# A change to a kernel

A Trainium2 kernel in Tile. Each change is traced through the code before it is run; then its result is given, and at the end why.

## The inputs

From the reference program:

~~~python
D_MODEL = 1024
BATCH = 1
SEQ = 1024
DEPTH = 1
CHUNK = 64
D_MIX = D_MODEL
SSD_WIDTH = D_MIX // 2
ATTN_WIDTH = D_MIX - SSD_WIDTH
SSD_HEAD_DIM = 64
SSD_HEADS = SSD_WIDTH // SSD_HEAD_DIM
SSD_GROUPS = 2
SSD_HPG = SSD_HEADS // SSD_GROUPS
SSD_STATE = 128
SSD_CONV = 4
SSD_CHUNK = CHUNK
XBC_DIM = SSD_WIDTH + 2 * SSD_GROUPS * SSD_STATE
ATTN_HEAD_DIM = 64
ATTN_HEADS = ATTN_WIDTH // ATTN_HEAD_DIM
LEFT_CHUNKS = 8
BAND = (LEFT_CHUNKS + 1) * CHUNK
MAX_REL = 128
N_REL = 2 * MAX_REL + 1
FFN_DIM = 2816
FFN_CONV = 3
ADA_DIM = 6 * D_MODEL
IN_SIZES = (SSD_WIDTH, XBC_DIM, SSD_HEADS, ATTN_WIDTH, ATTN_WIDTH, ATTN_WIDTH)
IN_DIM = sum(IN_SIZES)
IN_SPLITS = [int(v) for v in np.cumsum(IN_SIZES)[:-1]]
EPS = 1e-6
kernel_name = "hymba_ssd_chunkattn_convffn_adaln"
_drawn_inputs = setup_inputs
def setup_inputs(seed: int = 0) -> dict:
    key = jax.random.key(seed)
    ks = jax.random.split(key, 24)
    f32 = jnp.float32
    nrm = lambda k, shape, sc: jax.random.normal(k, shape, f32) * sc
    u = jax.random.uniform(ks[10], (DEPTH, SSD_HEADS), f32)
    dt0 = jnp.exp(u * (jnp.log(0.1) - jnp.log(0.001)) + jnp.log(0.001))
    return {
        "x": nrm(ks[0], (BATCH, SEQ, D_MODEL), 1.0),
        "c": nrm(ks[1], (BATCH, D_MODEL), 1.0),
        "norm_mix_w": 1.0 + nrm(ks[2], (DEPTH, D_MODEL), 0.05),
        "w_ada": nrm(ks[3], (DEPTH, D_MODEL, ADA_DIM), 0.02),
        "b_ada": nrm(ks[4], (DEPTH, ADA_DIM), 0.02),
        "w_in": nrm(ks[5], (DEPTH, D_MODEL, IN_DIM), D_MODEL ** -0.5),
        "ssd_conv_w": nrm(ks[6], (DEPTH, SSD_CONV, XBC_DIM), SSD_CONV ** -0.5),
        "ssd_conv_b": nrm(ks[7], (DEPTH, XBC_DIM), 0.02),
        "dt_bias": dt0 + jnp.log(-jnp.expm1(-dt0)),
        "a_log": jnp.log(jax.random.uniform(ks[8], (DEPTH, SSD_HEADS), f32, 1.0, 16.0)),
        "d_skip": 1.0 + nrm(ks[9], (DEPTH, SSD_HEADS), 0.1),
        "ssd_norm_w": 1.0 + nrm(ks[11], (DEPTH, SSD_WIDTH), 0.05),
        "rel_bias": nrm(ks[12], (DEPTH, ATTN_HEADS, N_REL), 0.5),
        "w_out": nrm(ks[13], (DEPTH, D_MIX, D_MODEL), D_MIX ** -0.5),
        "norm_ffn_w": 1.0 + nrm(ks[14], (DEPTH, D_MODEL), 0.05),
        "w_up": nrm(ks[15], (DEPTH, D_MODEL, 2 * FFN_DIM), D_MODEL ** -0.5),
        "ffn_conv_w": nrm(ks[16], (DEPTH, FFN_CONV, 2 * FFN_DIM), FFN_CONV ** -0.5),
        "w_down": nrm(ks[17], (DEPTH, FFN_DIM, D_MODEL), FFN_DIM ** -0.5),
        "final_norm_w": 1.0 + nrm(ks[18], (D_MODEL,), 0.05),
    }
def setup_inputs(seed=0):
    import zlib
    import numpy as np
    out = dict(_drawn_inputs(seed))
    spreads = {}
    factors = {'norm_mix_w': 3.016,
     'ssd_conv_b': 7.607,
     'd_skip': 27.256,
     'ssd_norm_w': 4.061,
     'rel_bias': 3.727,
     'norm_ffn_w': 2.862}
    for name, (base, spread) in spreads.items():
        noise = np.random.default_rng([zlib.crc32(name.encode()), seed]).standard_normal(out[name].shape)
        drawn = base * np.exp(spread * noise) if base else spread * noise
        out[name] = __import__('jax').numpy.asarray(drawn.astype(out[name].dtype))
    for name, factor in factors.items():
        out[name] = (out[name] * factor).astype(out[name].dtype)
    return out
~~~

## The kernel

This version passes the check below. Parts that the changes do not touch are left out, as marked.

~~~python
from contextlib import ExitStack
import numpy as np
import concourse.bass as bass
import concourse.tile as tile
from concourse import mybir
from concourse.masks import make_identity
from concourse._compat import with_exitstack
F32 = mybir.dt.float32
F32R = mybir.dt.float32r
AF = mybir.ActivationFunctionType
ALU = mybir.AluOpType
PSUM = bass.MemoryType.PSUM
P = 128
D = 1024
S = 1024
KT = D // P
NT = S // P
H = 512
FFN = 2816
NF = FFN // P
EPS = 1e-6
WZB = 4
PB = (2, 2, 0, 4)
GRID = 1.5 * 2.0 ** 17
CMODS = (0, 3, 3, 3, 3, 3, 3, 3, 0)
PRST = 4
# ... lines 27 to 33 stand in the diff
NPK = 264
SH_M, SC_M, G_M, SH_F, SC_F, G_F = (8 * i for i in range(6))
def f32(ap):
    return ap.bitcast(F32)
class InOrder:
    def __init__(self, tc, eng):
        self.tc, self.eng, self.on, self.last = tc, eng, False, None
    def __getattr__(self, name):
        op = getattr(self.eng, name)
        if not self.on:
            return op
        def issue(*a, **k):
            with self.tc.issue_after(self.last) if self.last else ExitStack():
                i = op(*a, **k)
            self.last = i.ins
            return i
        return issue
class Plan:
    TAIL = {"PE": 185, "V": 90, "A": 90, "G": 110, "D": 50}
    ALONE = ("m", "wl")
    WIDE = 1.06
    OVER = {"PE": 0, "V": 80, "A": 100, "G": 60}
    def __init__(self, start, slack):
        self.free = dict(start)
        self.tasks, self.done, self.order = {}, {}, []
        self.rings, self.slack, self.alone = {}, slack, 0
    def ring(self, name, n):
        self.rings[name] = [n, []]
    def add(self, name, eng, ns, deps=(), prio=0, ring=None, until=None, result=0, at=0):
        self.tasks[name] = (eng, ns * self.WIDE if eng in "VA" else ns, tuple(deps), prio, ring, until, result, at)
    def ready(self, task):
        eng, _, deps, _, ring, _, _, at = task
        t = at
        for d in deps:
            if d not in self.done:
                return None
            t = max(t, self.done[d] - (self.TAIL[eng] + self.OVER.get(eng, 0) if self.tasks[d][0] == eng else 0))
        if ring:
            n, used = self.rings[ring]
            if len(used) >= n:
                if used[-n] not in self.done:
                    return None
                t = max(t, self.done[used[-n]])
        return t
    def run(self):
        left = dict(self.tasks)
        users = {}
        for k, t in left.items():
            for d in t[2]:
                users.setdefault(d, []).append(k)
        open_ = {k: 0 for k, t in left.items() if all(d in self.done for d in t[2])}
        while left:
            best, cand = {}, []
            for k in open_:
                t = left[k]
                r = self.ready(t)
                if r is None:
                    continue
                s = max(r, self.free.get(t[0], 0)) if t[0] != "D" else r
                if k[0] in self.ALONE:
                    s = max(s, self.alone)
                cand.append((s, t[3], k, t))
            assert cand, sorted(left)[:20]
            first = min(c[0] for c in cand)
            e = min((c for c in cand if c[0] == first), key=lambda c: c[1])[3][0]
            s, _, k, t = min((c for c in cand if c[3][0] == e and c[0] <= first + self.slack),
                             key=lambda c: (c[1], c[0]))
            eng, ns, deps, _, ring, until, result, _ = t
            if eng != "D":
                self.free[eng] = s + ns - min(self.OVER[eng], ns - 50)
            self.done[k] = s + ns + result + self.TAIL[eng]
            if k[0] in self.ALONE:
                self.alone = s + ns
            if ring:
                self.rings[ring][1].append(until or k)
            self.order.append((s, k))
            del left[k]
            del open_[k]
            for u in users.get(k, ()):
                if u in left and all(d in self.done for d in left[u][2]):
# ... lines 114 to 122 left out
def attention_plan(start=85850, slack=60, ahead=(0.72, 1.18)):
    pl = Plan({"PE": start, "V": start + 300, "A": start + 600, "G": start - 3000}, slack)
    for name, n in (("s", 2), ("p", 8), ("tp", 2), ("pt", 3), ("pv", 1), ("acc", 1), ("wh", 2)):
        pl.ring(name, n)
    pl.add(("FE", 5, 0, 0), "D", 0, [("F", 5, 0, 1, 23)])
    pl.rings["wh"][1].extend([("F", 1, 0, 1, 23), ("F", 1, 1, 1, 23)])
    V = {128: 300, 256: 420, 384: 560, 512: 690, 640: 810}
# ... lines 130 to 139 left out
    for n, c in enumerate(chain):
        p, which, hh = c
        for j in range(24):
# ... lines 143 to 146 left out
            ring = (None if j or c == (5, 0, 1) else "s" if p > 4 else "acc")
            pl.add(k, "PE", 227, deps, fprio(24 * n + j), ring, ("FE",) + c)
            prev = k
        if p < 4:
# ... lines 151 to 154 left out
            pl.add(("FE",) + c, "D", 0, [("FV",) + c])
            pl.add(("MV",) + c, "D", 4000, [("FV",) + c])
# ... lines 157 to 160 left out
    for n, (p, which) in enumerate(ws):
# ... lines 162 to 167 left out
        pl.add(("ld", p, which), "D", 4000, [("wl",) + ws[n - 2]] if n > 1 else [], at=at)
# ... lines 169 to 171 left out
    for p in range(4):
        for h in range(2):
            n = 2 * p + h
            if p:
                deps = [("X", (n - 3) // 2, 7, (n - 3) % 2)] if n >= 3 else []
                pl.add(("B", p, h), "D", 3600, deps, at=95000)
                pl.add(("M", p, h), "G", 330, [("B", p, h)], 4 * p + h)
            else:
                pl.add(("B", p, h), "D", 0, at=92000 + 1900 * h)
                pl.add(("M", p, h), "G", 330, [("B", p, h)], 4 * p)
        for g in range(2):
            for h in range(2):
                u = 4 * p + 2 * g + h
                for r in range(4):
# ... lines 186 to 196 left out
                    else:
                        pl.add(("S", p, i, h), "D", 0, [], 0, "s", ("X", p, i, h))
# ... lines 199 to 203 left out
        for g in range(2):
            for h in range(2):
# ... lines 206 to 226 left out
                for r in range(4):
                    i = 4 * g + r
                    last = max(t for t, bank in enumerate(BANKS[g]) if any(r in key_rows(g, j) for j in bank))
                    pl.add(("PF", p, i, h), "D", 0, [("T", p, g, h, last)])
# ... lines 231 to 234 left out
    for n in range(7):
        deps = ([], [("m", 0)], [("VL", 2, 2, 0), ("VL", 2, 2, 1)], [("VL", 3, 2, 0), ("VL", 3, 2, 1)])[n] if n < 4 else [
            ("X", 2, 7, 0), ("X", 2, 7, 1)]
        pl.add(("mload", n), "D", 8000 if n < 2 else 7000 if n < 4 else 9000, deps, at=start + 11000)
# ... lines 239 to 241 left out
def tile_block(ctx: ExitStack, tc: tile.TileContext, x, ccol, pk, w_ada, w_first, w_ft, w_z,
               w_out, w_up, w_down, bias, fnw, xt, out, dbg=None):
    nc = tc.nc
    V, A, T, G = (InOrder(tc, e) for e in (nc.vector, nc.scalar, nc.tensor, nc.gpsimd))
# ... lines 246 to 249 left out
        T.matmul(ps, lh, rh, start=start, stop=False, skip_group_check=more)
        T.matmul(ps, lh, rl, start=False, stop=False, skip_group_check=more)
        T.matmul(ps, ll, rh, start=False, stop=stop, skip_group_check=more)
# ... lines 253 to 260 left out
    const = ctx.enter_context(tc.tile_pool(name="const", bufs=1))
    rw = ctx.enter_context(tc.tile_pool(name="rw", bufs=1, reuse_waits="tile"))
    es_l = ExitStack()
    wu = es_l.enter_context(tc.tile_pool(name="wu", bufs=2, reuse_waits="tile"))
    dram = ctx.enter_context(tc.tile_pool(name="dram", bufs=1, space=bass.MemoryType.DRAM))
    pkc = const.tile([P, KT + NFFN], F32, name="pkt")
    cc, pkt = pkc[:, 0:KT], pkc[:, KT:]
    pkr = const.tile([P, NPK - NFFN], F32, name="pkr")
    rows_ = rw.tile([P, 2, D], F32, tag="w0", name="rows")
    rowa, rowb = rows_[:, 0, :], rows_[:, 1, :]
    raws = rw.tile([P, 2, D], F32, tag="w1", name="raws")
# ... lines 272 to 298 left out
    def mod_col(ft, t, at=None, q=None):
        with tc.issue_after(q) if q else ExitStack():
            mload[0] = nc.sync.dma_start(t, w_ada[ft]).ins
# ... lines 302 to 334 left out
    psv = es_p1.enter_context(tc.tile_pool(name="psv", bufs=1, space=PSUM, reuse_waits="tile"))
    es_0 = ExitStack()
    s0 = es_0.enter_context(tc.tile_pool(name="s0", bufs=1, side="right"))
    ps0b = es_0.enter_context(tc.tile_pool(name="ps0b", bufs=1, space=PSUM, side="right"))
    es_0a = ExitStack()
    ps0 = es_0a.enter_context(tc.tile_pool(name="ps0", bufs=1, space=PSUM))
    def qk_tile(dt):
        return qkp.tile([P, 1024], dt, tag="qk", name="qk")
    amix2 = const.tile([P, 16], F32, name="amix")
    amix, am1 = amix2[:, 0:8], amix2[:, 8:16]
    bmix = const.tile([P, 8], F32, name="bmix")
    affn = const.tile([P, 8], F32, name="affn")
    bffn = const.tile([P, 8], F32, name="bffn")
    def mod_scale(dst, sc, nw, kt, n=1):
        t = stat(n)
        V.tensor_tensor(t, modc[:, sc + kt:sc + kt + n], pkt[:, B_ADA + sc + kt:B_ADA + sc + kt + n],
                        ALU.add)
        V.scalar_tensor_tensor(dst[:, kt:kt + n], t, 1.0, pkr[:, nw - NFFN + kt:nw - NFFN + kt + n],
                               op0=ALU.add, op1=ALU.mult)
    def mod_shift(dst, sh, kt, n=1):
        return V.tensor_tensor(dst[:, kt:kt + n], modc[:, sh + kt:sh + kt + n],
                        pkt[:, B_ADA + sh + kt:B_ADA + sh + kt + n], ALU.add)
    na2 = const.tile([P, 16], F32, name="na")
    na, ctmp = na2[:, 0:8], na2[:, 8:16]
    qk = {}
    vv = vp.tile([P, NT, 2, 2, 2, 64], F32R, name="v")
    def new_pair(p):
        names = ("kl", "kh", "q") if p == 1 else ("q", "kh", "kl")
        qk[p] = {n: [qk_tile(F32R) for _ in range(2)] for n in names}
    evs = []
    def ev_tile():
        return evs[-1]()
    def evac_steps(p, which, hh, ps):
        d = qk[p]
        c = slice(hh * 512, hh * 512 + 512)
        up, dn = slice(64, 128), slice(0, 64)
        def move(dst, o, src, r, sc):
            nc.sync.dma_start(f32(dst[o, c]), f32(src[r, sc]))
        if which == 0:
            q0, q1 = d["q"]
            lo = ev_tile()
            qc, lc = q0[:, c], lo
            A.activation(qc, ps, AF.Copy, scale=0.125)
            move(q1, up, q0, up, c)
            yield
            vi = V.scalar_tensor_tensor(lc, ps, 0.125, f32(qc), op0=ALU.mult, op1=ALU.subtract)
            move(q1, dn, lo, up, slice(0, 512))
            move(q0, up, lo, dn, slice(0, 512))
        else:
            (kh0, kh1), (kl0, kl1) = d["kh"], d["kl"]
            hc, lc = kh0[:, c], kl0[:, c]
            A.activation(hc, ps, AF.Copy)
            for o in (up, dn):
                move(kh1, o, kh0, up, c)
            yield
            vi = V.tensor_tensor(lc, ps, f32(hc), ALU.subtract)
            for o in (up, dn):
                move(kl1, o, kl0, up, c)
            for t in (kh0, kl0):
                move(t, up, t, dn, c)
        yield vi
    def evac_qk(*a):
        return list(evac_steps(*a))[1]
    def s_tile():
        return ps1.tile([P, 1024], F32, tag="s", bufs=2, name="s")
    def score_half(p, i, h):
        d = qk[p]
        j0 = max(0, i - 4)
        n = (i - j0 + 1) * P
        parts = [(0, n)] if n <= 512 else [(0, 320), (320, 320)]
        st = s_tile()
        for pi, (a, w) in enumerate(parts):
            for ti, kn in enumerate(("kh", "kl")):
                T.matmul(st[:, 512 * pi:512 * pi + w], d["q"][h][:, i * P:(i + 1) * P],
                         d[kn][h][:, j0 * P + a:j0 * P + a + w], start=ti == 0, stop=ti == 1)
        return st
    def norm_to(xt, dst, ms):
        return A.activation(dst, xt, AF.Square, scale=1.0 / 32.0, accum_out=ms)
    def h_tp(hh, kt):
        tps = ps0.tile([P, 512], F32, tag="tp0", bufs=2, name="tp0")
        for j in range(4):
# ... lines 416 to 421 stand in the diff
        rrow.append(ps0.tile([P, 512], F32, tag="tp0", bufs=2, name="rrow"))
        for j in range(4):
            T.transpose(rrow[0][:, j * P:(j + 1) * P], xr[4 + j].to_broadcast([P, P]), ident)
    def h_steps(kt):
        tmp = s0.tile([P, 512], F32, tag="hf", bufs=2, name="hf")
        V.tensor_tensor(tmp, xts[4 + kt // 2][:, 512 * (kt % 2):512 * (kt % 2) + 512], rrow[0], ALU.mult)
        yield
        hi, lo = ht(1, kt)
        tmp = c4(tmp)
        ab = dict(scale=amix[:, kt:kt + 1], bias=bmix[:, kt:kt + 1])
        A.activation(hi, tmp, AF.Identity, **ab)
        yield
        A.activation(tmp, tmp, AF.Identity, **ab)
        V.tensor_tensor(lo, tmp, f32(hi), ALU.subtract)
        yield
    def h_block(hh, kt, tps=None):
        tmp = s0.tile([P, 512], F32, tag="hf", bufs=2, name="hf")
        if hh == 0:
            src = h_tp(0, kt) if tps is None else tps
        else:
            src = tmp
            V.tensor_tensor(tmp, xts[4 + kt // 2][:, 512 * (kt % 2):512 * (kt % 2) + 512], rrow[0], ALU.mult)
        hi, lo = ht(hh, kt)
        src, tmp = c4(src), c4(tmp)
        ab = dict(scale=amix[:, kt:kt + 1], bias=bmix[:, kt:kt + 1])
        A.activation(hi, src, AF.Identity, **ab)
        i = A.activation(tmp, src, AF.Identity, **ab)
        return i, V.tensor_tensor(lo, tmp, f32(hi), ALU.subtract)
    wsh = s0.tile([P, KT, 768], F32R, name="wsh")
    wsl = yp.tile([P, 4096], F32R, tag="y", name="wsl")[:, 0:5 * 768].rearrange(
        "p (a b) -> p a b", a=5)
    wsl2 = s0.tile([P, 3, 768], F32R, name="wsl2")
    def ws_lo(kt):
        return wsl[:, kt, :] if kt < 5 else wsl2[:, kt - 5, :]
    xts = []
    for st in range(NT):
        xts.append(qk_tile(F32))
    new_pair(0)
    def x_load(st):
        return nc.sync.dma_start(xts[st], x[st * P:(st + 1) * P, :])
    def x_square(st, eng):
        ms = stat()
        junk = (s0.tile([P, D], F32, tag="junk", name="junk") if eng is A
                else wu.tile([P, 1024], F32, tag="wh", name="xjunk"))
        if eng is A:
            norm_to(xts[st], junk, ms)
            if st > 3:
                A.activation(ms, ms, AF.Identity, bias=mhalf[:, 7:8])
        else:
            V.tensor_tensor_reduce(out=junk, in0=xts[st], in1=xts[st], scale=1.0 / D, scalar=EPS,
                                   op0=ALU.mult, op1=ALU.add, accum_out=ms)
        return ms
    rlast = []
    def x_rstd(ms):
        r = stat()
        with tc.issue_after(rlast[0]) if rlast else ExitStack():
            rlast[:] = [G.tensor_tensor(r, ms, mhalf[:, 0:1], ALU.pow).ins]
        return r
    def x_scale(st, r, eng, c=slice(0, D)):
        xc = xts[st][:, c]
        if eng is A:
            A.activation(xc, xc, AF.Copy, scale=r)
        else:
            V.tensor_scalar(xc, xc, r, None, op0=ALU.mult)
    ones = xts[NT - 1][:, 0:P]
    warm = psv.tile([P, 512], F32, tag="pv", bufs=1, name="warm")
    def warm_up(n):
        for _ in range(n):
            T.matmul(warm[:, 0:P], ident, ident, start=True, stop=True)
    G.memset(ones, 1.0)
    for st in range(4):
        xl3 = x_load(st)
    V.on = A.on = T.on = True
    A.activation(stat(), mhalf[:, 0:1], AF.Tanh)
    warm_up(WARM[0])
    V.tensor_scalar(cc, cc, 0.5, None, op0=ALU.mult)
    A.activation(ctmp, cc, AF.Tanh)
    V.scalar_tensor_tensor(ctmp, ctmp, 1.0, cc, op0=ALU.add, op1=ALU.mult)
    diag = rowb.rearrange("p (a b) -> p a b", a=KT)
    crow = []
    for j in range(2):
        k = slice(4 * j, 4 * j + 4)
        V.tensor_tensor(diag[:, k], ident.unsqueeze(1).to_broadcast([P, 4, P]),
                        ctmp[:, k].unsqueeze(2).to_broadcast([P, 4, P]), ALU.mult)
        crow.append(ps0b.tile([P, 512], F32, tag="acc0", bufs=2, name="crow"))
        T.matmul(crow[j], ones, rowb[:, 512 * j:512 * j + 512], start=True, stop=True)
    warm_up(WARM[1])
    V.scalar_tensor_tensor(am1, pkt[:, B_ADA + SC_M:B_ADA + SC_M + 8], 1.0, pkt[:, NMIX:NMIX + 8],
                           op0=ALU.add, op1=ALU.mult)
    def row_c(j):
        V.tensor_copy(rowa[:, 512 * j:512 * j + 512], crow[j])
    adw = wu.tile([P, 2, 1024], F32, tag="w2", bufs=1, name="adat2")
    md_t = [wu.tile([P, 1024], F32, tag="wh", name="adat"), adw[:, 0, :]]
    md_p = stat(4)
    for n, t in enumerate(md_t):
        for j in range(2):
            c = slice(512 * j, 512 * j + 512)
            with tc.issue_after(xl3.ins):
                ml = nc.sync.dma_start(t[:, c], w_ada[(SC_M, SH_M)[n]][:, c])
    def mod_dot(k):
        n, j = divmod(k, 2)
        t = md_t[n][:, 512 * j:512 * j + 512]
        V.tensor_tensor_reduce(out=t, in0=t, in1=crow[j], scale=1.0, scalar=0.0,
                               op0=ALU.mult, op1=ALU.add, accum_out=md_p[:, k:k + 1])
        if k == 1:
# ... lines 527 to 532 stand in the diff
    for st in range(4):
# ... lines 534 to 540 stand in the diff
            row_c(1)
        if st < 1:
            x_scale(st, rs[st], V)
    x_scale(1, rs[1], A)
    for st in (2, 3):
        x_scale(st, rs[st], A, first)
    def first_qk(acc, n, hh, kts, js=slice(0, 4)):
        w = slice(n * P, (n + 1) * P)
        for kt in kts:
            mm3(c4(acc)[:, js], wsh[:, kt, w], ws_lo(kt)[:, w], *(t[:, js] for t in ht(hh, kt)),
                kt == 0 and js.start == 0, kt == KT - 1, hh == 0)
    def first_v(vps, hh, kts, bs=range(4)):
        for b in bs:
            for kt in kts:
                mm3(vps[b], hth[hh][:, b, kt, :], htl[hh][:, b, kt, :], wsh[:, kt, 256:768],
                    ws_lo(kt)[:, 256:768], kt == 0, kt == KT - 1)
    def evac_v(vps, hh, b):
        o = vv[:, 4 * hh + b].rearrange("p q h s d -> p (q h) s d")
# ... lines 559 to 567 stand in the diff
        for h in range(2):
            t = rowb[:, 512 * h:512 * h + 512]
            with tc.issue_after(xload.ins):
                nc.sync.dma_start(t, bias[h][:, 128:640])
            G.memset(t[0:64, 448:512], -1e30)
            be.append(t)
    xr = {}
    for hh in range(2):
        accs = [ps0.tile([P, 512], F32, tag="acc0", bufs=2, name="acc0") for n in range(2)]
        vps = [psv.tile([P, 512], F32, tag=t, bufs=1, name="vps") for t in ("acc", "pv")]
        vps += [ps0b.tile([P, 512], F32, tag="acc0", bufs=2, name="vps") for n in range(2)]
        split_at = KT - (1, 4)[hh]
        evs.append(lambda: s0.tile([P, D], F32R, tag="junk", name="evl")[:, 0:512])
        tail = range(split_at, KT)
# ... lines 582 to 587 stand in the diff
                    mod_col(SC_M + kt, wu.tile([P, 1024], F32, tag="wh", name="adat"), at, ml)
                    mod_col(SH_M + kt, adw[:, kt % 2, :], last_lo.ins if kt == 2 else at, ml)
                    V.scalar_tensor_tensor(amix[:, kt:kt + 1], modc[:, SC_M + kt:SC_M + kt + 1],
                                           pkt[:, NMIX + kt:NMIX + kt + 1], am1[:, kt:kt + 1],
                                           op0=ALU.mult, op1=ALU.add)
                    bm = mod_shift(bmix, SH_M, kt)
                t = raw_tile(768)
                if kt > 5:
                    with tc.issue_after(mload[0]):
                        ml = x_load(kt - 2).ins
                    with tc.issue_after(i.ins):
                        xr[kt - 2] = x_rstd(x_square(kt - 2, A))
                with tc.issue_after(ml):
                    wload = nc.sync.dma_start(t, w_first[kt])
                with tc.issue_after(bm.ins) if not kt else ExitStack():
                    whi = A.activation(wsh[:, kt, :], t, AF.Copy) if kt else V.tensor_copy(wsh[:, kt, :], t)
                with tc.issue_after(bm.ins):
                    wlo = V.tensor_tensor(ws_lo(kt), t, f32(wsh[:, kt, :]), ALU.subtract)
                for st in range(4, NT):
                    if XL[st - 4] == kt:
                        V.tensor_copy(xts[st][:, 0:1], amix[:, min(kt, 5):min(kt, 5) + 1])
                        if st > 5:
                            with tc.issue_after(wload.ins):
# ... lines 611 to 617 stand in the diff
                        hb = h_block(1, k)
                    if k == 3:
                        wpin = hb
                    mpin = [hb[1].ins]
            if hh == 0 and kt == 0:
                for st in (2, 3):
                    x_scale(st, rs[st], A, rest)
            if hh == 0 and kt < KT - 1:
                tps = h_tp(0, kt + 1)
            if hh == 0 and kt == 0:
                warm_up(WARM[5])
                V.on = A.on = T.on = False
            if hh == 0:
                for st in range(4, NT):
                    if XS[st - 4] == kt and st > 5:
                        with tc.issue_after((last_lo if st == 7 else i).ins):
                            xr[st] = x_rstd(x_square(st, V if st == 7 else A))
                if kt == KT - 1:
                    for k in range(4):
                        with tc.issue_after(xload.ins):
                            xload = nc.sync.dma_start(xts[4 + k], xt[k])
                        if k == 1:
                            bias_early()
                    with tc.issue_after(xload.ins):
                        nc.sync.dma_start(pkr, pk)
            if kt < split_at:
                for n in range(2):
                    first_qk(accs[n], n, hh, (kt,))
                first_v(vps, hh, (kt,))
        T.on, T.last = True, None
        if hh == 0:
            steps = h_steps(0)
            V.on = A.on = True
            V.last = A.last = None
            for b in range(4):
                first_v(vps, 0, tail, (b,))
                if b == 2:
                    rstd_row()
                    next(steps)
                evac_v(vps, 0, b)
                if b > 1:
                    next(steps)
            vlast = V.last
            for n in range(2):
                first_qk(accs[n], n, 0, tail)
                evac_qk(0, n, 0, accs[n])
            V.on = A.on = False
        else:
            for n in range(2):
                first_qk(accs[n], n, 1, tail)
                mpin.append(evac_qk(0, n, 1, accs[n]).ins)
            es_0a.close()
            ps1 = es_p1.enter_context(tc.tile_pool(name="ps1", bufs=1, space=PSUM,
                                                   reuse_waits="tile"))
            for b in range(4):
                first_v(vps, 1, tail, (b,))
                if b == 0:
                    s00 = [score_half(0, 0, h) for h in BOTH]
                evac_v(vps, 1, b)
        T.on = False
    es_0.close()
    with tc.issue_after(mpin[-1]):
        V.tensor_scalar(pkr[:, SNW:SCW], pkr[:, SNW:SCW], 512.0 ** 0.5, None, op0=ALU.mult)
    pp = es_at.enter_context(tc.tile_pool(name="pp", bufs=8, side="right", reuse_waits="tile"))
    bp = es_at.enter_context(tc.tile_pool(name="bp", bufs=3, side="right", reuse_waits="tile"))
    ptp = es_at.enter_context(tc.tile_pool(name="ptp", bufs=1, side="right", reuse_waits="tile"))
    evp = es_at.enter_context(tc.tile_pool(name="evp", bufs=1, side="right", reuse_waits="tile"))
    evs.append(lambda: evp.tile([P, 512], F32R, tag="ev", name="ev"))
    pst = es_p1.enter_context(tc.tile_pool(name="pst", bufs=1, space=PSUM, side="right",
                                           reuse_waits="tile"))
    ya = yp.tile([P, NT, 512], F32, tag="y", name="ya")
    for hh in range(2):
        nc.sync.dma_start(ya[:, 4 * hh:4 * hh + 4, 256:512], c4(xts[2 + hh]))
    pt = ptp.tile([P, 6, 512], F32R, name="pt")
    ptc = [0]
    def p_tile():
        return pp.tile([P, 640], F32, tag="p", name="p")
    def tp_tile():
        return pst.tile([P, 512], F32, tag="tp", bufs=2, name="tp")
    class Weighted:
# ... lines 698 to 700 left out
        def turn(self, t):
            p, g, h = self.at
            tps, used = tp_tile(), 0
            for j in BANKS[g][t]:
                for r in key_rows(g, j):
                    c = (j - max(0, 4 * g + r - 4)) * P
                    T.transpose(tps[:, used:used + P], probs[p, 4 * g + r, h][:, c:c + P], ident)
# ... lines 708 to 710 left out
            self.parts[t] = pt[:, 2 * k, 0:used], pt[:, 2 * k + 1, 0:used], tps[:, 0:used]
        def high(self, t):
            hi, lo, tps = self.parts[t]
            A.activation(hi, tps, AF.Copy)
        def low(self, t):
            hi, lo, tps = self.parts[t]
            V.tensor_tensor(lo, tps, f32(hi), ALU.subtract)
        def weigh(self, t):
            p, g, h = self.at
            if t == 0:
                self.pv = psv.tile([P, 512], F32, tag="pv", bufs=1, name="pv")
# ... lines 722 to 732 left out
        def copy(self):
            self.tl = ptp.tile([64, 512], F32, tag="tl", bufs=1, name="tl")
            A.activation(self.tl, self.pv[64:128, :], AF.Copy)
# ... lines 736 to 746 left out
    def conv_silu(ft, dst):
        if ft == 4:
            ps = rowb
        else:
            if ft == 6:
                ps = early["s"]
            else:
                wh, wl = wu_pair(w_ft[ft], A, V)
# ... lines 755 to 767 left out
    for which in range(2):
        with tc.issue_after(wpin[0].ins), tc.issue_after(wpin[1].ins):
            wfirst.append(wu_pair(w_ft[8 + which], A, V))
# ... lines 771 to 788 left out
        V.tensor_tensor_reduce(out=dst, in0=src, in1=bsl, scale=-1.0, scalar=3e38,
                               op0=ALU.add, op1=ALU.min, accum_out=nm)
# ... lines 791 to 810 left out
    def do_C(p, g, h):
        pairs[p, g, h].copy()
# ... lines 813 to 820 left out
    def do_ld(p, which):
        wts[p, which] = t = raw_tile()
        nc.sync.dma_start(t, w_ft[4 + 2 * (p - 4) if p > 3 else 6 + 2 * p + which])
# ... lines 824 to 832 left out
    def do_F(p, which, hh, j):
        if j == 0:
            if (which, hh) == (0, 0) and p < 4:
                new_pair(p)
            if p < 5:
                accs_[p, which, hh] = psv.tile([P, 512], F32, tag="acc", bufs=1, name="acc")
# ... lines 839 to 842 left out
        kt, k = divmod(j, 3)
# ... lines 844 to 864 left out
    def do_mload(n):
        if n < 4:
# ... lines 867 to 869 left out
            nc.sync.dma_start(t, w_ada[mod_[n][2]].rearrange("p (a b) -> p a b", a=NT))
        else:
            mod_[n] = qk_tile(F32), rowa, todo.pop(0)
            nc.sync.dma_start(mod_[n][0], w_ada[mod_[n][2]])
    def do_m(n):
        t, row, k = mod_[n]
        V.tensor_tensor_reduce(out=t, in0=t, in1=row, scale=1.0, scalar=0.0, op0=ALU.mult, op1=ALU.add,
                               accum_out=modc[:, k:k + 1])
# ... lines 878 to 901 left out
    acc_ = bcp.tile([P, 64], F32, name="acc")
# ... lines 903 to 908 left out
    wos = bcp.tile([P, 3, D], F32, name="wos")
# ... lines 910 to 913 left out
    def stage(slot):
        return wu.tile([P, D], F32, tag="wh", name="wst") if slot < 2 else wos[:, (1, 2, 0, 1, 2, 0)[slot - 2], :]
# ... lines 916 to 925 left out
    gbias = [pkt[:, B_ADA + o:B_ADA + o + 8] for o in (G_M, G_F)]
# ... lines 927 to 942 left out
    for ft in range(4):
        xt = bcp.tile([P, S], F32, tag="rm", bufs=2, name="xst")
        conv_mods(5 + ft, conv_silu(ft, xt))
        for hh in range(2):
            tps = tp_tile()
            for j in range(4):
                T.transpose(tps[:, j * P:(j + 1) * P], xt[:, (4 * hh + j) * P:(4 * hh + j + 1) * P],
                            ident)
            A.activation(xs[:, 4 * hh:4 * hh + 4, ft * P:(ft + 1) * P],
                         tps.rearrange("p (a b) -> p a b", a=4), AF.Copy)
# ... lines 953 to 975 left out
    def wout_store(slot, t):
        h = bcp.tile([P, D], F32R, tag="rm", bufs=2, name="woh")
# ... lines 978 to 986 left out
    wsd = [[dram.tile([P, D], F32, name=f"ws{n}{k}") for n in "hl"] for k in range(4)]
    acd = dram.tile([64, P], F32, name="acd")
    wzp = es_t.enter_context(tc.tile_pool(name="wzp", bufs=1, side="right", reuse_waits="tile"))
    def wz_weights(ch):
# ... lines 991 to 993 left out
        for a in range(4):
# ... lines 995 to 997 left out
            nc.sync.dma_start(t, w_z[ch, :, a * 520:(a + 1) * 520])
# ... lines 999 to 1002 left out
    def z_tile(ch, st, wz):
        if st < 2 or st // 2 == (3, 2)[ch]:
            ps = psv.tile([P, 512], F32, tag=("acc", "pv")[st % 2], bufs=1, name="zps")[:, 0:260]
        else:
            ps = s_tile()[:, 0:260]
        for kt in range(KT):
# ... lines 1009 to 1152 left out
    T.on = False
# ... lines 1154 to 1209 left out
    def ssd_turn(c, y):
        tps = x_tile()
        for j in range(4):
            pe(T.transpose, tps[:, j * P:(j + 1) * P], y[:, j * P:(j + 1) * P], ident)
        turned.append(A.activation(xs[:, c, :], tps, AF.Copy).ins)
    x1d = dram.tile([S, D], F32, name="x1d")
# ... lines 1216 to 1290 left out
        V.scalar_tensor_tensor(ms, m[0], EPS, m[1], op0=ALU.add, op1=ALU.add)
# ... lines 1292 to 1344 left out
    def h_raw(sts):
        g, half = len(sts), sts[0] // 4
        for k0 in range(0, KT, 4 // g):
            tps = x_tile()
            for a in range(4 // g):
                kt = k0 + a
                for i, st in enumerate(sts):
                    o = (a * g + i) * P
                    T.transpose(tps[:, o:o + P], x1[kt // 4][:, st, kt % 4 * P:(kt % 4 + 1) * P], ident)
            for a in range(4 // g):
# ... lines 1355 to 1357 left out
                i_, sc, bs = tps[:, a * g * P:(a + 1) * g * P], affn[:, kt:kt + 1], bffn[:, kt:kt + 1]
# ... lines 1359 to 1503 left out
    T.on = True
# ... lines 1505 to 1509 left out
    V.on = A.on = True
# ... lines 1511 to 1539 left out
    hcb.tile([P, D], F32, tag="s0", name="s0")
# ... lines 1541 to 1588 left out
    V.on = A.on = T.on = False
# ... lines 1590 to 1596 left out
    bufs = {}
    def buf(name, n=D):
# ... lines 1599 to 1867 left out
        V.tensor_tensor(ot[row][:, halves[0]], p1[row], fnr[:, halves[0]], ALU.mult)
    def out_lo(row, r, eng=A):
        o = ot[row][:, halves[0]]
        if eng is A:
            A.activation(o, o, AF.Copy, scale=r)
        else:
            G.tensor_scalar(o, o, r, 1.0, op0=ALU.mult, op1=ALU.mult)
        out_dma(row, halves[0])
    def last_steps(row, ps, o=None):
        for j, (ab, k) in enumerate(last):
            if o is None:
                step(W, ab, k, (row,))
            else:
                half_step(ps, ab, k, slice(row * P, (row + 1) * P), o, row == 3 and o is right and j == 0)
    def row_r(row):
        return rstd2((sq[row, 0], sq[row, 1]))
    E = ps4.tile([P, 512], F32, tag="e3", name="dn")[:, 0:256]
    fold(3, right, W[3][:, right])
    base, both, ms, r3 = stat(), stat(), stat(), stat()
    V.tensor_scalar(base, sq[3, 1], EPS, None, op0=ALU.add)
    last_steps(0, W[0])
    fold(0, full, W[0])
    square(0, 0, p1[0])
    out_w(0)
    last_steps(1, W[1])
    r = row_r(0)
    fold(1, full, W[1])
    out_hi(0, r)
    square(1, 0, p1[1])
    out_lo(0, r)
    out_w(1)
    last_steps(2, W[2])
    r = row_r(1)
    fold(2, full, W[2])
    out_hi(1, r)
    square(2, 0, p1[2])
    out_lo(1, r, G)
    last_steps(3, W[3][:, left], left)
    fold(3, left, W[3][:, left])
    r = row_r(2)
    square(3, 0, p1[3][:, left])
    G.tensor_tensor(both, base, sq[3, 0], ALU.add)
    out_w(2)
    last_steps(3, E, right)
    out_hi(2, r)
    out_lo(2, r)
    fold(3, right, E)
    V.tensor_tensor_reduce(out=junk_()[:, 0:256], in0=p1[3][:, right], in1=p1[3][:, right], scale=1.0 / D,
                           scalar=both, op0=ALU.mult, op1=ALU.add, accum_out=ms)
    G.tensor_tensor(r3, ms, mhalf[:, 0:1], ALU.pow)
    out_hi(3, r3)
    for c in (left, right):
        V.scalar_tensor_tensor(ot[3][:, c], p1[3][:, c], r3, fnr[:, c], op0=ALU.mult, op1=ALU.mult)
        out_dma(3, c)
    T.on = V.on = A.on = False
    es_s.close()
    es_ht.close()
    es_l.close()
    es_h.close()
    es_y.close()
def _layout(i):
    a = {k: np.asarray(v) for k, v in i.items()}
    w_in = a["w_in"][0]
    cols = lambda v, n: v.reshape(n, P).T
    ex = lambda v: np.broadcast_to(v.reshape(1, -1), (P, v.size))
    fcw = a["ffn_conv_w"][0].reshape(3, 2, NF, P).transpose(3, 2, 1, 0).reshape(P, -1)
    pk = np.concatenate([
        cols(a["b_ada"][0], 48), cols(a["norm_mix_w"][0], 8), cols(a["norm_ffn_w"][0], 8),
        cols(a["ssd_norm_w"][0], 4),
        a["ssd_conv_w"][0].reshape(4, 8, P).transpose(2, 1, 0).reshape(P, -1),
        cols(a["ssd_conv_b"][0], 8), fcw, ex(a["dt_bias"][0]), ex(a["a_log"][0]), ex(a["d_skip"][0])],
        axis=1)
    wq, wk, wv = (w_in[:, 1544 + 512 * j:1544 + 512 * (j + 1)] for j in range(3))
    pairs = [w[:, p * P:(p + 1) * P] for p in range(4) for w in (wq, wk, wv)]
    w_first = np.concatenate([pairs[j] for j in (0, 1, 2, 5, 8, 11)], axis=1).reshape(KT, P, 768)
    ft = [w_in[:, 512 + P * j:512 + P * (j + 1)] for j in range(8)] + [pairs[j] for j in (3, 4, 6, 7, 9, 10)]
    w_ft = np.stack([w.reshape(KT, P, P).transpose(1, 0, 2).reshape(P, KT * P) for w in ft])
    wz = np.concatenate([w_in[:, 0:512], w_in[:, 1536:1544]], axis=1)
    w_z = wz.reshape(KT, P, 2, 260).transpose(2, 1, 0, 3).reshape(2, P, KT * 260)
    wb = a["w_up"][0].reshape(2, 4, P, 2, NF, P).transpose(4, 3, 0, 2, 1, 5).reshape(NF, 2, 2, P, 512)
# ... lines 1948 to 1956 stand in the diff
    return {k: np.ascontiguousarray(v) for k, v in arrs.items()}
def kernel(**inputs):
    import concourse.bacc as bacc
    from concourse.bass_utils import run_bass_kernel_spmd
    nc = bacc.Bacc("TRN2", target_bir_lowering=False, num_devices=1,
                   dynamic_dma_scratch_size=1024)
    arrays, args = {}, []
    for name, v in _layout(inputs).items():
        arrays[f"in_{name}_dram"] = v
        args.append(nc.dram_tensor(f"in_{name}_dram", v.shape, mybir.dt.from_np(v.dtype),
                                   kind="ExternalInput").ap())
    o = nc.dram_tensor("out_0_dram", (S, D), F32, kind="ExternalOutput").ap()
    with tile.TileContext(nc, schedule_with_timeline_sim=True) as tc:
        tile_block(tc, *args, o)
    r = run_bass_kernel_spmd(nc, [arrays], core_ids=[0])
    return np.asarray(r.results[0]["out_0_dram"]).reshape(1, S, D)
~~~

## The check

Each version is built for the chip and then run in the instruction-level simulator with its race detector on. The run must end, and the outputs must be finite and agree with the reference within bounds. A version can fail by a data race, a semaphore race, a deadlock, NaN or inf, wrong values, a read of memory that it has not written, or a refusal by the build. The simulator fills memory that was never written with NaN and refuses most reads of bytes that still belong to an earlier tile. Tile gives a tile its slot at its first write; tiles of one tag take their slots in the order in which the code first writes them, while other ready work may be reordered; a deadlock over slots is found when the kernel is built.

## Change 1, to the kernel above

~~~diff
--- before.py
+++ after.py
@@ -27,7 +27,7 @@
 BOTH, H0, H1 = (0, 1), (0,), (1,)
 XL = (3, 4, 7, 7)
 XS = (4, 6, 7, 7)
-WARM = (5, 8, 10, 1, 1, 3)
+WARM = (5, 8, 7, 0, 1, 3)
 KH = NF // 2
 B_ADA, NMIX, NFFN, SNW, SCW, SCB, FCW, DTB, ALOG, DSK = (
     0, 48, 56, 8, 12, 44, 52, 184, 192, 200)
@@ -416,6 +416,8 @@
             T.transpose(tps[:, j * P:(j + 1) * P], xts[4 * hh + j][:, kt * P:(kt + 1) * P], ident)
             if hh + kt == 0 and j < 3:
                 warm_up(WARM[j + 2])
+                if j == 0:
+                    mod_product()
         return tps
     rrow = []
     def rstd_row():
@@ -527,6 +529,10 @@
             for j in range(2):
                 V.scalar_tensor_tensor(amix[:, 0:1], md_p[:, j:j + 1], pkt[:, NMIX:NMIX + 1],
                                        amix[:, 0:1] if j else am1[:, 0:1], op0=ALU.mult, op1=ALU.add)
+    mps = psv.tile([P, 512], F32, tag="acc", bufs=1, name="mps")
+    def mod_product():
+        for k in range(4):
+            T.matmul(mps[:, 0:1], md_t[1][:, k * P:(k + 1) * P], ctmp[:, k:k + 1], start=k == 0, stop=k == 3)
     row_c(0)
     first, rest = slice(0, 256), slice(256, D)
     rs = []
@@ -534,7 +540,6 @@
         ms = x_square(st, A)
         if st == 3:
             mod_dot(0)
-            mod_dot(1)
         V.tensor_scalar(ms, ms, EPS, None, op0=ALU.add)
         rs.append(x_rstd(ms))
         if st == 0:
@@ -559,9 +564,9 @@
         split(o[:, :, 0, :], o[:, :, 1, :], vps[b][:, 0:256].rearrange("p (a d) -> p a d", d=64), A, V)
         V.tensor_copy(xts[2 + hh][:, 256 * b:256 * b + 256], vps[b][:, 256:512])
     def mods_first():
-        for k in (2, 3):
+        for k in (1, 3):
             mod_dot(k)
-        return V.scalar_tensor_tensor(bmix[:, 0:1], md_p[:, 2:3], pkt[:, B_ADA + SH_M:B_ADA + SH_M + 1],
+        return V.scalar_tensor_tensor(bmix[:, 0:1], mps[:, 0:1], pkt[:, B_ADA + SH_M:B_ADA + SH_M + 1],
                                       md_p[:, 3:4], op0=ALU.add, op1=ALU.add), ml.ins
     be = []
     def bias_early():
@@ -582,6 +587,7 @@
         for kt in range(KT):
             if hh == 0:
                 if kt == 0:
+                    tps = h_tp(0, 0)
                     bm, ml = mods_first()
                 else:
                     at = last_lo.ins if kt == 1 else wlo.ins
@@ -611,7 +617,7 @@
                                 xload = x_load(st)
             if hh == 0:
                 with tc.issue_after(whi.ins) if kt == 6 else ExitStack():
-                    i, last_lo = h_block(0, kt, tps=tps if kt else None)
+                    i, last_lo = h_block(0, kt, tps=tps)
             elif kt < 3:
                 for k in ((1, 2, 3), (4, 5), (6, 7))[kt]:
                     with tc.issue_after(vlast) if k == 1 else ExitStack():
@@ -1948,9 +1954,12 @@
     w_up = np.stack([wb[:, 0, 0], wb[:, 0, 1], wb[:, 1, 1], wb[:, 1, 0]], axis=2)
     r = np.arange(P)[:, None] - np.arange(640)[None, :] + 512
     idx = np.clip(r, -128, 128) + 128
+    w_ada = a["w_ada"][0].T.reshape(48, P, D).copy()
+    sh = a["w_ada"][0][0:512, SH_M * P:(SH_M + 1) * P]
+    w_ada[SH_M, :, 0:512] = sh.reshape(4, P, P).transpose(1, 0, 2).reshape(P, 512)
     arrs = dict(
         x=a["x"][0], ccol=np.concatenate([cols(a["c"][0], KT), pk[:, 0:NFFN]], axis=1), pk=pk[:, NFFN:],
-        w_ada=a["w_ada"][0].T.reshape(48, P, D), w_first=w_first, w_ft=w_ft, w_z=w_z,
+        w_ada=w_ada, w_first=w_first, w_ft=w_ft, w_z=w_z,
         w_out=a["w_out"][0].reshape(KT, P, D), w_up=w_up, w_down=a["w_down"][0].reshape(NF, P, D),
         bias=a["rel_bias"][0][:, idx], fnw=np.broadcast_to(a["final_norm_w"][None, :], (P, D)),
         xt=a["x"][0, 512:].T.reshape(4, 2, P, 512).transpose(0, 2, 1, 3).reshape(4, P, D))
~~~

### Trace

**Step 1. Hunks in order.**
- `WARM` goes from `(5, 8, 10, 1, 1, 3)` to `(5, 8, 7, 0, 1, 3)`: fewer dummy matmuls into `warm` (psv, tag "pv").
- `h_tp`: at hh=kt=0, j=0 it calls `mod_product()` after the warm-up.
- New tile `mps` (psv, tag "acc", [P,512] F32) and `mod_product`: four fp32 matmuls into column 0.
- In the `st == 3` branch, `mod_dot(1)` goes.
- `mods_first` runs k = 1, 3 instead of 2, 3; `bmix` column 0 reads `mps[:, 0:1]` instead of `md_p[:, 2:3]`.
- `tps = h_tp(0, 0)` is issued before `mods_first()`, and `h_block` receives `tps=tps` always.
- `_layout`: block SH_M of `w_ada` gets columns 0:512 rearranged.

**Step 2. WARM.** The indices used are `WARM[0]`, `[1]`, `[j + 2]` for j = 0, 1, 2, and `[5]`. `warm_up(0)` runs an empty loop. `warm` is still first written by `warm_up(WARM[0])`, and no code reads it. Only a count changes.

**Step 3. Does the new host layout match the product?**
- `sh = w[0:512, 0:128]`, since SH_M = 0. `reshape(4, P, P).transpose(1, 0, 2)` puts `w[128k+p, j]` at `[p, 128k+j]`.
- The matmul takes `md_t[1][:, k*P:(k+1)*P]` as stationary operand and `ctmp[:, k:k+1]` as moving operand. The Trainium skill's TensorE page gives `lhsT.T @ rhs`, so out[j] = sum over p of w[128k+p, j] · ctmp[p, k].
- `cols(a["c"][0], KT)` is `reshape(8, P).T`, so column k, partition p holds c[128k+p]. After `(tanh+1)*cc`, with cc halved, `ctmp` is silu(c).
- For k = 0, a middle k = 2 and k = 3 the rows are 0–127, 256–383 and 384–511. The sum covers inputs 0–511.
- The other half is `mod_dot(3)`: n=1, j=1, columns 512:1024 of the same tile, untouched by the rearrangement, times `crow[1]`. `crow[1]` is the ones-by-diag product over k = 4..7, which is c[512:1024].

The halves tile 0–1023 once each. `bmix` is mps + b_ada + md_p[:, 3], the former formula.

**Step 4. Does anything else read the rearranged block as plain rows?** The printed loads are `w_ada[(SC_M, SH_M)[n]]` (indices 8 and 0), `mod_col(SC_M + kt…)` and `mod_col(SH_M + kt…)` with kt from 1 to 7, and `do_mload` with indices from `mod_`/`todo`, whose filling lines are left out. Index 0 is already consumed into `bmix[:, 0:1]` here, and `mod_shift(bmix, SH_M, kt)` is called only in the `else` branch, kt ≥ 1. No printed line reads block 0 a second time. The `.copy()` makes the array writable, and its shape remains (48, 128, 1024).

**Step 5. Is every value for amix present before use?** `mod_dot(0)` runs at st = 3 and writes `md_p[:, 0:1]`. `mod_dot(1)` now runs in `mods_first`; its `if k == 1` branch then computes `amix[:, 0:1]` from `am1` with columns 0 and 1 of `md_p`. The first reader is `h_block(0, 0)`, through `scale=amix[:, kt:kt + 1]`, issued after `mods_first`. Column 2 of `md_p` is never written now, and its only printed reader was replaced. `md_p` was already live up to `mods_first` for column 3, so its lifetime does not grow.

`mod_dot(1)` writes `md_t[0][:, 512:]` in place. The next users of tag "wh" are the loads of kt = 1 onward, written later in code order. Nothing conflicts.

**Step 6. The slot and bank of mps.** Tag "acc" in psv has one slot. `mps` is first written by `mod_product` during `h_tp(0, 0)` and last read by the `bmix` instruction. The next tile of the tag is `vps[0]`, first written in `first_v` at kt = 0, later in code. That write needs products of `wsh[:, 0]`, whose copy is issued after `bm.ins`, so it already lies behind the read; the slot release orders it too. The tag already existed with the same shape, so PSUM does not grow: two psv banks, two ps0b, two tp0 and two acc0 make eight.

The PSUM page warns that `first_mm` clears bits over the whole bank and quadrants. The group k = 0..3 is contiguous on T, with start at k = 0, and no other group is open in that bank; the transposes go to tp0 and the warm-ups to "pv". The three untouched groups of columns of `mps` are never read.

**Step 7. Are the operands legal?** The matmul is fp32 SBUF by fp32 SBUF into PSUM, K = 128, M = 128, N = 1, one bank. `crow` uses plain F32 matmul already with defined results. The `bmix` instruction on VectorE reads one tensor from PSUM (`mps`), a [P,1] scalar from `pkt` and a tensor from `md_p`, both SBUF; the page allows at most one PSUM tensor input. Nothing is refused here.

**Step 8. Who writes the matmul's inputs, and does a later write race?** `md_t[1]` = `adw[:, 0, :]` is filled by two DMAs, one per 512 columns; `mod_product` reads the first half. Formerly `mod_dot(2)` overwrote that half in place; no one needs that junk. The next DMA into `adw[:, 0, :]` is `mod_col(SH_M + 2, adw[:, kt % 2, :])` at kt = 2, and it must follow both the four matmuls and `mod_dot(3)`. Tile tracks this write-after-read from the access history of the tile, so a wait is made. `ctmp` is written by V well before, and ordered for PE by the same tracking.

**Step 9. Can the forced orders form a cycle?** V, A and T are all in order here. T: crow matmuls, warm-ups, transposes of `xts[0]`, seven warm-ups, `mod_product`, then transposes of `xts[1..3]`. V: …`x_scale(0)`, `mod_dot(0)`, the st = 3 add, `mod_dot(1)`, amix, `mod_dot(3)`, `bmix`.
- `bmix` waits for `mod_product`, which waits for the `xts[0]` transposes, and these wait for `x_scale(0)`, earlier on V.
- The later transposes wait for A's `x_scale(1)` and `x_scale(2, 3, first)`, issued on A before the loop; these wait on `rs`, from V's adds, all ahead of `mods_first`.
- The DMAs for `md_t` follow `xl3`, which waits on nothing of T.

Every edge points back in code order, so no ring appears. The two `crow` banks are last read by `mod_dot(0)`/`row_c` and `mod_dot(3)`; `vps[2]` and `vps[3]` take them afterwards.

**Step 10. The moved h_tp.** `mod_product` is defined before the call; `h_tp(0, 0)` is called exactly once, because `h_block(0, 0)` no longer calls it (`tps` is not None). The transposes at kt = 0 read columns 0:128, inside `first` = 0:256, already scaled for st 2 and 3. `tps` for later trips comes from `h_tp(0, kt + 1)`. The `rest` scaling still follows `h_block`, and precedes `h_tp(0, 1)` as before.

**Step 11. Weighing.** No fault was met. The riskiest new access is V's read of `mps[:, 0:1]` before `vps[0]` takes the "acc" slot; it is closed by `vps[0]` being first written in `first_v`, after `mods_first` in code and behind `bm.ins`. Remaining doubt lies in unseen lines that might load `w_ada[0]` again. The forecast is a pass.

Verdict before the run: it passes the check (chance of passing: 92 in 100).

### Result

The version passed the check. It also gave the right result on a Trainium2 chip.

## Why change 1 passed

A near version read memory that it had not written, or went out of bounds:

~~~text
RuntimeError: Attempt to read data for psum tensor mps_172 (id: 4) accessed memory that's uninitialized
~~~

From that version to this one:

~~~diff
--- before.py
+++ after.py
@@ -588,4 +588,5 @@
             if hh == 0:
                 if kt == 0:
+                    tps = h_tp(0, 0)
                     bm, ml = mods_first()
                 else:
@@ -617,5 +618,5 @@
             if hh == 0:
                 with tc.issue_after(whi.ins) if kt == 6 else ExitStack():
-                    i, last_lo = h_block(0, kt, tps=tps if kt else None)
+                    i, last_lo = h_block(0, kt, tps=tps)
             elif kt < 3:
                 for k in ((1, 2, 3), (4, 5), (6, 7))[kt]:
~~~

The place most easily broken is VectorE's read of `mps[:, 0:1]` in `mods_first`: the bytes are written only by `mod_product()`, which is hidden inside `h_tp` at `hh + kt == 0`, j == 0. The line that keeps it right is `tps = h_tp(0, 0)`, placed before `bm, ml = mods_first()`. The four matmuls, k = 0..3, are then traced first, so Tile records a read-after-write dependency and makes the `bmix` instruction wait for them. `h_block(0, kt, tps=tps)` uses the same tile, so `h_tp(0, 0)` is not called again.

In the near version the first line is missing and `tps if kt else None` makes `h_block` call `h_tp(0, 0)` itself, after `mods_first`. The read of `mps` then precedes its only writer in code order, so no dependency on the write exists. That matches the message, which names `mps_172` as uninitialized; the message does not name the reading instruction, but the one printed reader of `mps` is the `bmix` instruction.

The deciding rule comes from the code and the message, with Tile's tracking of dependencies in traced order: a read waits only for writes traced before it. The sum is also whole: the product covers inputs 0–511, and `mod_dot(3)` covers 512–1023. The near version on a chip: not run.

The trace in hindsight. The forecast was right. Steps 6, 9 and 10 decided it: `mod_product` runs in the moved `h_tp(0, 0)`, ahead of `bmix`. Step 11, though, named the reuse of the "acc" slot as the riskiest point; the near run shows it was the write before the read.

Step 3 is false at "which is c[512:1024]": `crow[1]` is built from `ctmp`, so it holds silu(c) for 512–1023. Step 6 is false at "The three untouched groups of columns": only column 0 of 512 is written, leaving 511 untouched columns.

Step 4 rested partly on left-out lines for `todo`; the pass settles the doubt that another load of block 0 spoils the checked output.

To carry over. When a value moves to a new PSUM tile whose writer sits inside a helper, find where that helper is first called and check that the call comes before the first read in code order, because Tile orders a read only after writes already traced.
